# A change to a kernel

A Trainium2 kernel in Tile. Each change is traced through the code before it is run; then its result is given, and at the end why.

## The inputs

From the reference program:

~~~python
D_MODEL = 1024
BATCH = 1
SEQ = 2048
DEPTH = 1
CHUNK = 64
D_MIX = 2 * D_MODEL
SSD_WIDTH = D_MIX // 2
SSD_HEAD_DIM = 64
SSD_HEADS = SSD_WIDTH // SSD_HEAD_DIM
SSD_GROUPS = 2
SSD_STATE = 128
SSD_CONV = 4
SSD_XBC = SSD_WIDTH + 2 * SSD_GROUPS * SSD_STATE
ML_WIDTH = D_MIX - SSD_WIDTH
ML_HEADS = 8
ML_HEAD_DIM = ML_WIDTH // ML_HEADS
ML_CONV = 4
IN_COLS = (SSD_WIDTH + SSD_XBC + SSD_HEADS) + (4 * ML_WIDTH + 2 * ML_HEADS)
MOE_GROUPS = 4
EXPERTS_PER_GROUP = 8
N_EXPERTS = MOE_GROUPS * EXPERTS_PER_GROUP
TOP_K = 2
D_EXPERT = D_MODEL // 2
EPS = 1e-6
STAB_INIT = -1e30
kernel_name = "hybrid_ssd_mlstm_hiermoe_block"
_drawn_inputs = setup_inputs
def setup_inputs(seed: int = 0) -> dict:
    key = jax.random.key(seed)
    ks = jax.random.split(key, 26)
    nrm = lambda k, s, sc: jax.random.normal(k, s, jnp.float32) * sc
    dt0 = jnp.exp(jax.random.uniform(ks[6], (DEPTH, SSD_HEADS), jnp.float32, math.log(1e-3), math.log(1e-1)))
    return {
        "x": jax.random.normal(ks[0], (BATCH, SEQ, D_MODEL), jnp.float32),
        "norm1_w": 1.0 + nrm(ks[1], (DEPTH, D_MODEL), 0.02),
        "w_in": nrm(ks[2], (DEPTH, D_MODEL, IN_COLS), D_MODEL ** -0.5),
        "ssd_conv_w": nrm(ks[3], (DEPTH, SSD_CONV, SSD_XBC), SSD_CONV ** -0.5),
        "ssd_conv_b": nrm(ks[4], (DEPTH, SSD_XBC), 0.02),
        "ssd_dt_bias": dt0 + jnp.log(-jnp.expm1(-dt0)),
        "ssd_a_log": jnp.log(jax.random.uniform(ks[5], (DEPTH, SSD_HEADS), jnp.float32, 1.0, 16.0)),
        "ssd_d": 1.0 + nrm(ks[7], (DEPTH, SSD_HEADS), 0.1),
        "ssd_norm_w": 1.0 + nrm(ks[8], (DEPTH, SSD_WIDTH), 0.02),
        "ml_conv_w": nrm(ks[9], (DEPTH, ML_CONV, 2 * ML_WIDTH), ML_CONV ** -0.5),
        "ml_conv_b": nrm(ks[10], (DEPTH, 2 * ML_WIDTH), 0.02),
        "ml_i_bias": nrm(ks[11], (DEPTH, ML_HEADS), 0.1),
        "ml_f_bias": 3.0 + 3.0 * jax.random.uniform(ks[12], (DEPTH, ML_HEADS), jnp.float32),
        "ml_norm_w": 1.0 + nrm(ks[13], (DEPTH, ML_WIDTH), 0.02),
        "w_out": nrm(ks[14], (DEPTH, D_MIX, D_MODEL), D_MIX ** -0.5),
        "norm2_w": 1.0 + nrm(ks[15], (DEPTH, D_MODEL), 0.02),
        "router_g_w": nrm(ks[16], (DEPTH, D_MODEL, MOE_GROUPS), D_MODEL ** -0.5),
        "router_g_b": nrm(ks[17], (DEPTH, MOE_GROUPS), 0.01),
        "router_e_w": nrm(ks[18], (DEPTH, D_MODEL, N_EXPERTS), D_MODEL ** -0.5),
        "router_e_b": nrm(ks[19], (DEPTH, N_EXPERTS), 0.01),
        "exp_w_gate": nrm(ks[20], (DEPTH, N_EXPERTS, D_MODEL, D_EXPERT), D_MODEL ** -0.5),
        "exp_w_up": nrm(ks[21], (DEPTH, N_EXPERTS, D_MODEL, D_EXPERT), D_MODEL ** -0.5),
        "exp_w_down": nrm(ks[22], (DEPTH, N_EXPERTS, D_EXPERT, D_MODEL), D_EXPERT ** -0.5),
        "norm_f_w": 1.0 + nrm(ks[23], (D_MODEL,), 0.02),
    }
def setup_inputs(seed=0):
    import zlib
    import numpy as np
    out = dict(_drawn_inputs(seed))
    spreads = {}
    factors = {'ssd_norm_w': 10.332,
     'ml_conv_b': 4.011,
     'ml_i_bias': 64.0,
     'ml_norm_w': 16.059,
     'router_g_b': 28.155,
     'router_e_b': 19.045,
     'norm_f_w': 8.469,
     'norm2_w': 4.923}
    for name, (base, spread) in spreads.items():
        noise = np.random.default_rng([zlib.crc32(name.encode()), seed]).standard_normal(out[name].shape)
        drawn = base * np.exp(spread * noise) if base else spread * noise
        out[name] = __import__('jax').numpy.asarray(drawn.astype(out[name].dtype))
    for name, factor in factors.items():
        out[name] = (out[name] * factor).astype(out[name].dtype)
    return out
~~~

## The kernel

This version passes the check below. Parts that the changes do not touch are left out, as marked.

~~~python
from contextlib import ExitStack
from itertools import chain, islice
import concourse.bass as bass
import concourse.tile as tile
from concourse import mybir
from concourse._compat import with_exitstack
F32 = mybir.dt.float32
F32R = mybir.dt.float32r
I32 = mybir.dt.int32
U32 = mybir.dt.uint32
AF = mybir.ActivationFunctionType
OP = mybir.AluOpType
PSUM = bass.MemoryType.PSUM
DRAM = bass.MemoryType.DRAM
D = 1024
S = 2048
T = 512
NB = S // T
L = 128
NC = T // L
KD = D // 128
SH = 16
MH = 8
NE = 32
ASIDE = (4, 5, 6, 7, 24, 25, 26, 27)
NG = 4
FE = 512
EPS = 1e-6
NEG = -1e30
Z0, X0, B0, DT0, Q0, K0, V0, O0, I0 = 0, 1024, 2048, 2560, 2576, 3600, 4624, 5648, 6672
KSCALE = 128 ** -0.5
# ... lines 32 to 37 stand in the diff
def bc(ap, shape):
    return ap.to_broadcast(shape)
@with_exitstack
def hybrid_block_kernel(ctx, tc, x, norm1_w, w_in, ssd_conv_w, ssd_conv_b, ssd_dt_bias, ssd_a_log,
                        ssd_d, ssd_norm_w, ml_conv_w, ml_conv_b, ml_i_bias, ml_f_bias, ml_norm_w,
                        w_out, norm2_w, router_g_w, router_g_b, router_e_w, router_e_b,
                        exp_w_gate, exp_w_up, exp_w_down, norm_f_w, out, nblk=NB, dbg=None):
    nc = tc.nc
    V, A, G, PE = nc.vector, nc.scalar, nc.gpsimd, nc.tensor
    dbg = dbg or {}
    consts = ctx.enter_context(tc.tile_pool(name="consts", bufs=1))
    dram = ctx.enter_context(tc.tile_pool(name="dram", bufs=1, space=DRAM))
    x1d = dram.tile([S, D], F32, name="x1d")
    rx, mx = ExitStack(), ExitStack()
    rt = rx.enter_context(tc.tile_pool(name="rt", bufs=1, side="right"))
    ps_s = ctx.enter_context(tc.tile_pool(name="ps_s", bufs=2, space=PSUM))
    ps_y = ctx.enter_context(tc.tile_pool(name="ps_y", bufs=2, space=PSUM))
    pers = mx.enter_context(tc.tile_pool(name="pers", bufs=1))
    hp = mx.enter_context(tc.tile_pool(name="hp", bufs=2))
    ring = mx.enter_context(tc.tile_pool(name="ring", bufs=6))
    blk = mx.enter_context(tc.tile_pool(name="blk", bufs=1))
    gcol = mx.enter_context(tc.tile_pool(name="gcol", bufs=2))
    wp = mx.enter_context(tc.tile_pool(name="wp", bufs=2))
    tmp = mx.enter_context(tc.tile_pool(name="tmp", bufs=2))
    ps_acc = mx.enter_context(tc.tile_pool(name="ps_acc", bufs=4, space=PSUM))
    def sc(shape, name):
        return ps_s.tile(shape, F32, name=name, tag="sc")
    def x_load(b):
        xt = []
        for i in range(4):
            if i % 2 == 0:
                xi = ring.tile([128, 2, D], F32, name="xi", tag="ring")
            nc.sync.dma_start(xi[:, i % 2, :], x[b * T + i * 128:b * T + i * 128 + 128, :])
            xt.append(xi[:, i % 2, :])
        return xt
    x0 = x_load(0)
    it = tmp.tile([128, 128], I32, name="it", tag="ta")
# ... lines 75 to 90 stand in the diff
    eio = consts.tile([128, NE], F32, name="eio")
    G.iota(eio, pattern=[[1, NE]], base=0, channel_multiplier=0, allow_small_or_imprecise_dtypes=True)
    gio = consts.tile([128, NE], F32, name="gio")
    G.iota(gio, pattern=[[1, NG], [0, NE // NG]], base=0, channel_multiplier=0,
           allow_small_or_imprecise_dtypes=True)
    tio = consts.tile([128, S // 128], F32, name="tio")
    G.iota(tio, pattern=[[128, S // 128]], base=0, channel_multiplier=1, allow_small_or_imprecise_dtypes=True)
    lst = dram.tile([NE * S, 8], I32, name="lst")
    ohs = consts.tile([128, NE], F32, name="ohs")
# ... lines 100 to 110 stand in the diff
    CW_S, CW_M, CB_S, CB_M, N1, NS, NM, N2 = 0, 48, 112, 124, 140, 148, 156, 164
    if True:
        rows = tmp.tile([128, 2, 128], F32, name="rows", tag="th", bufs=3)
        V.memset(rows, 0.0)
        def prow(at, src, n):
            r, j = at % 124, at // 124
            G.dma_start(rows[r:r + n, j, :], src)
        prow(CW_S, ssd_conv_w.rearrange("k (t p) -> (k t) p", p=128), 48)
        prow(CW_M, ml_conv_w.rearrange("k (t p) -> (k t) p", p=128), 64)
        prow(CB_S, ssd_conv_b.rearrange("o (t p) -> (o t) p", p=128), 12)
        prow(CB_M, ml_conv_b.rearrange("o (t p) -> (o t) p", p=128), 16)
        prow(N1, norm1_w.rearrange("o (t p) -> (o t) p", p=128), 8)
        prow(NS, ssd_norm_w.rearrange("o (t p) -> (o t) p", p=128), 8)
        prow(NM, ml_norm_w.rearrange("o (t p) -> (o t) p", p=128), 8)
        prow(N2, norm2_w.rearrange("o (t p) -> (o t) p", p=128), 8)
        for j, w in ((0, 124), (1, 48)):
            pp = sc([128, 128], "pp")
            PE.transpose(pp[:, :w], rows[:w, j, :], ident[:w, :w])
            V.tensor_copy(pcol[:, j * 124:j * 124 + w], pp[:, :w])
        V.tensor_scalar(pcol[:, 0:N1], pcol[:, 0:N1], 0.5, None, op0=OP.mult)
        V.tensor_scalar(pcol[:, NM:NM + 8], pcol[:, NM:NM + 8], 0.5, None, op0=OP.mult)
        def brow(dst, src):
            nc.sync.dma_start(dst, src.to_broadcast([128, src.shape[1]]))
        brow(gb[:, 0:16], ssd_dt_bias)
        brow(gb[:, 16:24], ml_i_bias)
        brow(gb[:, 24:32], ml_f_bias)
        brow(dco, ssd_d)
        brow(coef[:, 0:16], ssd_a_log)
        A.activation(coef[:, 0:16], coef[:, 0:16], AF.Exp)
        V.memset(coef[:, 16:24], 1.0)
        V.tensor_scalar(coef, coef, -1.0, None, op0=OP.mult)
        wgr = tmp.tile([128, KD, 32], F32, name="wgr", tag="cacc")
        w3 = w_in.rearrange("(k p) c -> p k c", p=128)
        nc.sync.dma_start(wgr[:, :, 0:16], w3[:, :, DT0:DT0 + 16])
        nc.sync.dma_start(wgr[:, :, 16:32], w3[:, :, I0:I0 + 16])
        for k in range(KD):
            n1 = pcol[:, N1 + k:N1 + k + 1]
            A.activation(wg[:, k, 0:32], wgr[:, k, :], AF.Copy, scale=n1)
            V.scalar_tensor_tensor(wg[:, k, 32:64], wgr[:, k, :], n1, wg[:, k, 0:32].bitcast(F32), op0=OP.mult,
# ... lines 150 to 154 left out
        for k in range(KD):
# ... lines 156 to 158 left out
        V.tensor_scalar(s, v.bitcast(I32), 1, None, op0=OP.arith_shift_right)
# ... lines 160 to 172 left out
    def rsqrt(pool, o, v, n):
        for _ in rsqrt_steps(pool, o, v, n):
            pass
    hist = pers.tile([128, 28, 3], F32, name="hist")
    G.memset(hist, 0.0)
    st = pers.tile([128, 2, T], F32, name="st")
    G.memset(st, 0.0)
    cst = pers.tile([128, MH, 129], F32, name="cst")
    G.memset(cst, 0.0)
    mlast = pers.tile([8, 1], F32, name="mlast")
# ... lines 183 to 185 left out
    br1 = pers.tile([128, T], F32R, name="br1")
    V.tensor_copy(br1, zro)
    br2 = pers.tile([64, T], F32R, name="br2")
    V.tensor_copy(br2, zro[0:64])
    def split(hi, lo, src, w=None):
# ... lines 191 to 197 left out
    def wpieces(w, r0, nk, c0, scale=None):
        for kp in range(nk // 2):
            raw = wp.tile([128, 2, T], F32, name="raw", tag="raw")
            a = r0 + kp * 256
            loads.append(nc.sync.dma_start(raw, w[a:a + 256, c0:c0 + T].rearrange("(k p) c -> p k c", p=128)))
# ... lines 203 to 208 left out
    def accs():
        return [ps_acc.tile([128, T], F32, name="acc", tag="acc") for _ in range(4)]
    def product(kind, w, r0, nk, c0, src, scale=None, side=iter(())):
        acc = accs()
        ps = wpieces(w, r0, nk, c0, scale)
        for k0 in range(0, nk, 2):
            two = [next(ps), next(ps)]
            for i in range(4):
# ... lines 217 to 226 left out
                with tc.issue_after(mm.ins):
                    next(side, None)
# ... lines 229 to 249 left out
        V.scalar_tensor_tensor(dest, t, 1.0, a, op0=OP.add, op1=OP.mult)
    def spaced(steps, first, every=1):
        for _ in range(first):
            yield
        for _ in steps:
            for _ in range(every):
                yield
    def whole(steps):
        for _ in steps:
            pass
    def h_prep(xt, hs):
# ... lines 261 to 263 left out
        two = [[hp.tile([128, 4, T], F32R, name=n, tag=n) for n in ("hh", "hl")] for q in range(2)]
        hs += [[t[:, k % 4, :] for t in two[k // 4]] for k in range(KD)]
        for i in range(4):
            junk = tmp.tile([128, T], F32, name="junk", tag="th", bufs=3)
            for n in range(2):
                A.activation(junk, xt[i][:, n * T:n * T + T], AF.Square, accum_out=ssq[:, i, n:n + 1])
        V.tensor_tensor(sst, ssq[:, :, 0], ssq[:, :, 1], op=OP.add)
        V.tensor_scalar(sst, sst, 1.0 / D, EPS, op0=OP.mult, op1=OP.add)
# ... lines 272 to 285 left out
    def gates1(hs, to):
        gp = ps_y.tile([64, T], F32, name="gp", tag="py")
        for k in range(KD):
            for n in range(2):
                PE.matmul(gp, wg[:, k, :], hs[k][n], start=k + n == 0, stop=k + n == KD)
# ... lines 291 to 295 left out
        for c in range(NC):
            PE.matmul(gt[:, c, :], gs[:, c * L:c * L + L], selg, start=True, stop=True)
        yield
        gg = gcol.tile([128, NC, 32], F32, name="gg")
        V.tensor_tensor(gg, gt, bc(gb[:, None, :], [128, NC, 32]), op=OP.add)
# ... lines 301 to 305 left out
        A.activation(sy, sy, AF.Exp, scale=-1.0)
        sd = rt.tile([128, NC, 24], F32, name="sd")
        V.tensor_scalar(sd, sy, 2.0, None, op0=OP.add)
        V.reciprocal(sd, sd)
        V.tensor_tensor(sy, sy, sd, op=OP.mult)
        V.tensor_tensor(sd, sy, sy, op=OP.mult)
        sq = rt.tile([128, NC, 24], F32, name="sq")
        V.tensor_scalar(sq, sd, 1.0 / 17, None, op0=OP.mult)
        for d in (15, 13, 11, 9, 7, 5, 3):
            V.scalar_tensor_tensor(sq, sq, 1.0 / d, sd, op0=OP.add, op1=OP.mult)
        V.scalar_tensor_tensor(sq, sq, 1.0, sy, op0=OP.add, op1=OP.mult)
        V.tensor_scalar(sa, sa, 0.0, None, op0=OP.max)
        dt = gcol.tile([128, NC, 24], F32, name="dt")
        V.scalar_tensor_tensor(dt, sq, 2.0, sa, op0=OP.mult, op1=OP.add)
        ad = gcol.tile([128, NC, 24], F32, name="ad")
        V.tensor_tensor(ad, dt, bc(coef[:, None, :], [128, NC, 24]), op=OP.mult)
        to += [gg, dt, ad]
    def gates2(gg, dt, ad, to):
        cp = sc([128, 2, NC * 24], "cp")
        adf = ad.rearrange("p c h -> p (c h)")
        PE.matmul(cp[:, 0, :], tri, adf, start=True, stop=True)
# ... lines 327 to 331 left out
        eacs = gcol.tile([128, NC, SH], F32, name="eacs")
        A.activation(eacs, cum[:, :, 0:16], AF.Exp)
        etot = gcol.tile([128, NC, SH], F32, name="etot")
        A.activation(etot, tot[:, :, 0:16], AF.Exp)
        dec = gcol.tile([128, NC, SH], F32, name="dec")
# ... lines 337 to 373 left out
    def route_half(n, x1, r, alloc):
# ... lines 375 to 379 left out
        for i in range(5):
            if i < 4:
                junk = alloc([128, T], F32, name="junk", tag="th", bufs=3)
                A.activation(junk, x1[:, i, n * T:n * T + T], AF.Square, accum_out=r["s2"][:, i, n:n + 1])
# ... lines 384 to 397 left out
    def route(b, r):
        sq = rt.tile([128, 4], F32, name="rsq")
# ... lines 400 to 402 left out
        V.tensor_tensor(sq, r["s2"][:, :, 0], r["s2"][:, :, 1], op=OP.add)
        V.tensor_scalar(sq, sq, 1.0 / D, EPS, op0=OP.mult, op1=OP.add)
        rsqrt(rt, r2, sq, 4)
# ... lines 406 to 418 left out
        V.tensor_reduce(pg, ge, axis=mybir.AxisListType.X, op=OP.add)
        V.reciprocal(pg, pg)
        em = rt.tile([128, 4, NE], F32, name="em", tag="em")
        V.tensor_tensor(em, bc(gio[:, None, :], [128, 4, NE]), bc(gi[:, :, None], [128, 4, NE]), op=OP.is_equal)
# ... lines 423 to 434 left out
        V.tensor_scalar(sm, ex, 1.0, None, op0=OP.add)
# ... lines 436 to 438 left out
        oh = rt.tile([128, 2, 4, NE], F32, name="oh")
        for n in range(2):
            V.tensor_tensor(oh[:, n], bc(eio[:, None, :], [128, 4, NE]), bc(ei[:, :, n:n + 1], [128, 4, NE]),
                            op=OP.is_equal)
        ob = rt.tile([128, 4, NE], F32, name="ob", tag="em")
        V.tensor_tensor(ob, oh[:, 0], oh[:, 1], op=OP.add)
        pre = rt.tile([128, 5, NE], F32, name="pre")
# ... lines 446 to 448 left out
        pr = sc([128, 4, NE], "pr")
# ... lines 450 to 454 left out
        for n in range(2):
            V.tensor_tensor(oh[:, n], oh[:, n], pr, op=OP.mult)
            V.tensor_reduce(rk[:, :, n], oh[:, n], axis=mybir.AxisListType.X, op=OP.add)
        sl = rt.tile([128, 4, 2], I32, name="sl")
        V.scalar_tensor_tensor(sl, ei, float(S), rk, op0=OP.mult, op1=OP.add)
        tk = tio[:, 4 * b:4 * b + 4]
        key = rt.tile([128, 4, 2], F32, name="key")
        V.tensor_scalar(key, rk, 256.0, float(NE), op0=OP.is_ge, op1=OP.mult)
        V.tensor_tensor(key, key, ei, op=OP.add)
        en = rt.tile([128, 4, 2, 8], I32, name="ent")
        G.memset(en, 0)
        ef = en.bitcast(F32)
# ... lines 467 to 470 left out
        V.tensor_copy(en[:, :, :, 0], bc(tk[:, :, None], [128, 4, 2]))
        V.tensor_copy(ef[:, :, :, 2], gt)
        V.tensor_copy(ef[:, :, :, 3], bc(r2[:, :, None], [128, 4, 2]))
        if b == nblk - 1:
            pc = sc([1, NE], "pcnt")
            PE.matmul(pc, ones[:, 0:1], ohs, start=True, stop=True)
            V.tensor_scalar(cnt[:, 0:NE], pc, 63.0, None, op0=OP.add)
            V.tensor_scalar(cnt[:, NE:2 * NE], pc, 127.0, None, op0=OP.add)
            V.tensor_reduce(cnt[:, 2 * NE:], cnt[:, NE:2 * NE], axis=mybir.AxisListType.X, op=OP.max)
            V.tensor_scalar(cnt[:, 0:NE], cnt[:, 0:NE], 6, None, op0=OP.arith_shift_right)
            V.tensor_scalar(cnt[:, NE:], cnt[:, NE:], 7, None, op0=OP.arith_shift_right)
        return (last, lexp), en, sl
    def enlist(en, sl, i, n):
        d = G.indirect_dma_start(out=lst, out_offset=bass.IndirectOffsetOnAxis(ap=sl[:, i, n:n + 1], axis=0),
                                 in_=en[:, i, n, :], in_offset=None)
        for o in scat[1:]:
            tc.declare_no_dep(d.ins, o.ins, reason="other entries")
        after(d, scat[:1])
        scat.append(d)
# ... lines 490 to 502 left out
    def routed(b, x1, rs):
        yield from route_half(1, x1, rs, tmp.tile)
        _, en, sl = route(b, rs)
        todo.extend((en, sl, i, n) for i in range(4) for n in range(2))
# ... lines 507 to 511 left out
    def moe(x1, rs):
        me = ExitStack()
        wr_ = me.enter_context(tc.tile_pool(name="m_raw", bufs=RAW, reuse_waits="tile"))
        wk = me.enter_context(tc.tile_pool(name="m_w", bufs=WK, reuse_waits="tile"))
        pa = me.enter_context(tc.tile_pool(name="m_pa", bufs=4, space=PSUM, reuse_waits="tile"))
        seq = [i % NG * (NE // NG) + i // NG for i in range(NE)]
        def piece(raw, *subs):
            hi = wk.tile([128, 2, T], F32R, name="hi", tag="hi")
# ... lines 520 to 527 left out
        def load(w, e, r, c):
            raw = wr_.tile([128, 2, T], F32, name="mraw", tag="mraw")
            w = w[e] if isinstance(e, int) else w[bass.ds(e, 1)].rearrange("o r c -> (o r) c")
            loads.append(nc.sync.dma_start(raw, w[r:r + 256, c:c + T].rearrange("(k p) c -> p k c", p=128)))
            return raw
        def up_pieces(e):
            for kp in range(KD // 2):
                for w in (exp_w_gate, exp_w_up):
                    yield piece(load(w, e, kp * 256, 0), V)
        def down_pieces(e):
            for n in range(2):
                for fp in range(2):
                    yield piece(load(exp_w_down, e, fp * 256, n * T), V, G)
        def stream():
            yield from up_pieces(seq[0])
            for i, e in enumerate(seq):
                if i + 1 < NE:
                    yield from up_pieces(seq[i + 1])
                yield from down_pieces(e)
        ahead, rest = [], stream()
        def feed(n, side=iter(())):
            for _ in range(n):
                ahead.extend(islice(rest, 1))
                for _ in range(SIDE):
                    next(side, None)
        def pull(n):
            feed(n - len(ahead))
            w = ahead[:n]
            del ahead[:n]
            return w
        with tc.tile_pool(name="m_r", bufs=2, side="right", reuse_waits="tile") as mr:
            whole(route_half(1, x1, rs, mr.tile))
            whole(scaled(x1, mr.tile))
            whole(stores(x1d, S - T, x1))
            last, en, sl = route(nblk - 1, rs)
            for i in range(4):
                for n in range(2):
                    enlist(en, sl, i, n)
        with tc.issue_after(last[0].ins), tc.issue_after(last[1].ins):
            feed(FIRST)
        rx.close()
        mp = me.enter_context(tc.tile_pool(name="m_x", bufs=2, reuse_waits="tile"))
# ... lines 570 to 576 stand in the diff
            V.memset(t, 0.0)
        def gather(dst, src, en):
            return G.indirect_dma_start(out=dst, out_offset=None, in_=src,
                                        in_offset=bass.IndirectOffsetOnAxis(ap=en[:, 0:1], axis=0),
                                        bounds_check=S - 1, oob_is_err=False)
        def pair(n, name):
            return [mp.tile([128, n, 128], F32R, name=name + p) for p in "hl"]
        def turn(dst, src):
            hi, lo = dst
            for q in range(hi.shape[1] // 4):
                p = sc([128, 4, 128], "mt")
                for k in range(4):
                    PE.transpose(p[:, k, :], src[:, (4 * q + k) * 128:(4 * q + k) * 128 + 128], ident)
                split(hi[:, 4 * q:4 * q + 4, :], lo[:, 4 * q:4 * q + 4, :], p)
        def entry(at):
            en = mp.tile([128, 8], I32, name="en", bufs=10)
            after(nc.sync.dma_start(en, lst[at, :]), scat)
            return en
        def passes(p, x, k, w, first, last):
            for n, (a, ww) in enumerate(((x[0], w[0]), (x[1], w[0]), (x[0], w[1]))):
                PE.matmul(p, a[:, k, :], ww, start=first and n == 0, stop=last and n == 2)
        def up(t, x, w, k0):
            for i, ww in enumerate(w):
                k = k0 + i // 2
                passes(pas[t][i % 2], x, k, ww, k == 0, k == KD - 1)
        def both(p, x, k, w, first, last):
            one = [(p, x[0][:, k, :], w[0]), (p[0:64], x[0][:, k, 0:64], w[1])]
            for n, (o, a, ww) in enumerate(one[::-1] if last else one):
                PE.matmul(o, a, ww, start=first and n == 0, stop=last and n == 1)
        def up_half(x, w, k0):
            for i, ww in enumerate(w):
                k = k0 + i // 2
                both(pas[1][i % 2], x, k, ww, k == 0, k == KD - 1)
        def act_half(h, en):
            rs = en.bitcast(F32)[0:64, 3:4]
            u = mp.tile([64, T], F32, name="u", bufs=1)
            pg, pu = pas[1]
            A.copy(h[0:64], pg[64:128])
            A.activation(u, pu[64:128], AF.Copy, scale=rs)
            V.tensor_tensor(h[0:64], pg[0:64], h[0:64], op=OP.add)
            V.scalar_tensor_tensor(u, pu[0:64], rs, u, op0=OP.mult, op1=OP.add)
            A.activation(h[0:64], h[0:64], AF.Silu, scale=rs)
            G.tensor_tensor(h[0:64], u, h[0:64], op=OP.mult)
        def turn_half(dst, src, n):
            p = sc([128, n, 64], "mt")
# ... lines 622 to 628 stand in the diff
            for g in range(2):
                V.scalar_tensor_tensor(pv, pys[n][64 * g:64 * g + 64], en.bitcast(F32)[0:64, 2:3], pv,
                                       op0=OP.mult, op1=OP.add)
        def act(t, h, en):
# ... lines 633 to 667 stand in the diff
            u = pull(4)
            return [p[k] for i in range(0, 4, 2) for k in range(2) for p in u[i:i + 2]]
        def pull_down():
            return [p for u in pull(2) for p in u]
        def more(n, side=iter(())):
            feed(min(n, WK - len(ahead)), side)
        order = ExitStack()
        order.enter_context(tc.manual_schedule())
        ens, ns, xs, hs, ht = {}, {}, {}, {}, {}
        def entries(i):
            ens[i] = [entry(slice(seq[i] * S + t * 128, seq[i] * S + t * 128 + 128)) for t in range(2)]
            ns[i] = nc.values_load(cnt[0:1, seq[i]:seq[i] + 1], engines=ENGS, min_val=0, max_val=S // 64)
        def fetch(i):
            d = gather(xgs[0], x1d, ens[i][0])
            with tc.If(ns[i] > 2):
                gather(xgs[1], x1d, ens[i][1])
            return d
        feed(START - FIRST)
        entries(0)
# ... lines 687 to 693 stand in the diff
            with tc.If(ns[0] < 4) as c:
                turn_half(xs[0][1], xgs[1], KD)
            with c.Else():
                turn(xs[0][1], xgs[1])
        n = len(loads)
        more(WK)
        after(loads[n], [d])
        fetch(1)
# ... lines 702 to 798 stand in the diff
            for e in range(NE):
                nt = nc.values_load(cnt[0:1, NE + e:NE + e + 1], min_val=0, max_val=S // 128)
                with tc.If(nt > 2):
                    wu = list(up_pieces(e))
                    wu = [p[k] for i in range(0, KD, 2) for k in range(2) for p in wu[i:i + 2]]
                    wd = [p for u in down_pieces(e) for p in u]
                    with tc.For_i(2, nt, 1) as t:
                        en = entry(bass.ds(t * 128 + e * S, 128))
                        gather(xgs[0], x1d, en)
                        x, h, hp = pair(KD, "x"), mp.tile([128, T], F32, name="h"), pair(4, "h")
# ... lines 809 to 822 stand in the diff
    g1, gate, side, store = [], [], iter(()), iter(())
    whole(gates1(hs, g1))
    whole(gates2(*g1, gate))
    for b in range(nblk):
        t0 = b * T
        dt, cum, eacs, etot, dec, vs, enm = gate
        def hsrc(k, hs=hs):
            return hs[k]
        acc = product("c", w_in, 0, KD, B0, hsrc, N1, side)
        whole(side)
        bn, ct, cbm = [], [], []
        bt = []
        for j in range(4):
            g = j % 2
            if j < 2:
                t = tmp.tile([128, T], F32, name="bt", tag="m", bufs=3)
                bt.append(t)
            else:
                t = blk.tile([128, T], F32, name="ct%d" % g)
                ct.append(t)
            conv(acc[j], 8 + j, t)
        def bc_turn():
            for g in range(2):
                p = sc([128, NC, 128], "tb")
                for c in range(NC):
                    PE.transpose(p[:, c, :], bt[g][:, c * L:c * L + L], ident)
                t = blk.tile([128, NC, 128], F32, name="bn%d" % g)
                A.copy(t, p)
                bn.append(t)
                yield
                p = sc([128, NC, L], "cb")
                for c in range(NC):
                    s = slice(c * L, c * L + L)
                    PE.matmul(p[:, c, :], bt[g][:, s], ct[g][:, s], start=True, stop=True)
                t = blk.tile([128, NC, L], F32, name="cbm%d" % g)
                V.tensor_tensor(t, p, bc(tri[:, None, :], [128, NC, L]), op=OP.mult)
                cbm.append(t)
                yield
        def ssd_x(g, side=iter(())):
            acc = product("c", w_in, 0, KD, X0 + g * T, hsrc, N1, side)
            whole(side)
            xs = ring.tile([128, NC, T], F32, name="xs", tag="ring")
            for j in range(4):
# ... lines 866 to 870 left out
                A.copy(xs[:, :, j * 128:j * 128 + 128], p)
            return xs
# ... lines 873 to 876 left out
        def ssd_scan(g, xs):
            hg = slice(8 * g, 8 * g + 8)
            for half in range(2):
                py = [ps_y.tile([128, T], F32, name="py", tag="py") for _ in range(2)]
                xd = []
                for ci in range(2):
                    c = 2 * half + ci
                    t = tmp.tile([128, T], F32, name="xd", tag="ta")
                    G.tensor_tensor(v64(t), v64(xs[:, c, :]), h64(dt[:, c, hg]), op=OP.mult)
                    xd.append(t)
                for q in range(4):
                    ar = sc([128, 2, 2, L], "ar")
                    sg = tmp.tile([128, 2, 2, L], F32, name="sg", tag="sg")
                    for j in range(2):
                        h = 8 * g + 2 * q + j
                        PE.matmul(ar[:, j], bc(selA[:, h:h + 1], [128, 128]),
                                  br1[:, half * 256:half * 256 + 256], start=True, stop=True)
                        for ci in range(2):
                            c = 2 * half + ci
                            V.scalar_tensor_tensor(sg[:, j, ci], ar[:, j, ci], cum[:, c, h:h + 1], neg,
# ... lines 897 to 899 left out
                    V.tensor_tensor(m.rearrange("p j c l -> p j (c l)"), sg.rearrange("p j c l -> p j (c l)"),
                                    bc(cbm[g][:, 2 * half:2 * half + 2].rearrange("p c l -> p (c l)")[:, None, :],
# ... lines 902 to 906 left out
                for ci in range(2):
                    c = 2 * half + ci
# ... lines 909 to 919 left out
                    G.tensor_tensor(v64(xs[:, c, :]), v64(xs[:, c, :]), h64(dco[:, hg]), op=OP.mult)
                    G.tensor_tensor(xs[:, c, :], xs[:, c, :], y, op=OP.add)
# ... lines 922 to 934 left out
        x1 = rt.tile([128, 4, D], F32, name="x1")
        def out_quarter(u, mh, ml, halves=(0, 1), side=iter(())):
            for n in halves:
                acc = product("t", w_out, u * T, 4, n * T, lambda k: (mh[:, k], ml[:, k]), side=side)
# ... lines 939 to 941 left out
        def ssd_gate(g, xs):
            acc = product("t", w_in, 0, KD, Z0 + g * T, hsrc, N1)
            sy2 = gcol.tile([128, 4], F32, name="sy2")
            for i in range(4):
# ... lines 946 to 949 left out
                V.tensor_tensor(xs[:, i, :], xs[:, i, :], z, op=OP.mult)
                A.activation(t, xs[:, i, :], AF.Square, accum_out=sy2[:, i:i + 1])
# ... lines 952 to 954 left out
            for i in range(4):
                V.tensor_scalar(xs[:, i, :], xs[:, i, :], ry[:, i:i + 1], None, op0=OP.mult)
        def ssd_turn(g, xs, m):
            return transposed(lambda c, j: xs[:, c, j * 128:j * 128 + 128], NS + 4 * g, m)
        def ml_qk(c0, ct0, u, side=iter(())):
            dst = ring.tile([128, 4, T], F32, name="qk", tag="ring")
            acc = product("c", w_in, 0, KD, c0 + u * T, hsrc, N1, side)
            whole(side)
# ... lines 963 to 965 left out
        def ml_v(u):
            v = ring.tile([128, NC, 4, 129], F32, name="v", tag="ring")
            G.memset(v[:, :, :, 128:129], 1.0)
            acc = product("t", w_in, 0, KD, V0 + u * T, hsrc, N1)
# ... lines 970 to 972 left out
        def ml_scan(u, q, k, v):
            for j in range(4):
                hd = 4 * u + j
                ub = sc([128, NC, L], "ub")
                PE.matmul(ub, bc(selA[:, 16 + hd:17 + hd], [128, 128]), br1, start=True, stop=True)
                sg = tmp.tile([128, NC, L], F32, name="msg", tag="sg")
                for c in range(NC):
                    V.scalar_tensor_tensor(sg[:, c], ub[:, c], vs[:, c, hd:hd + 1], neg, op0=OP.add, op1=OP.min)
# ... lines 981 to 988 left out
                PE.matmul(ib, bc(selB[:, hd:hd + 1], [64, 128]), br2, start=True, stop=True)
# ... lines 990 to 1033 left out
        def ml_gate(u, v, side=iter(())):
            acc = product("t", w_in, 0, KD, O0 + u * T, hsrc, N1, side)
            whole(side)
# ... lines 1037 to 1043 left out
        if b == 0:
            pad = tmp.tile([128, 32, 8], I32, name="pad", tag="th", bufs=3)
            G.memset(pad, 0)
            G.memset(pad[:, :, 0:1], S)
            scat.append(G.dma_start(lst.rearrange("(p a b) w -> p a (b w)", p=128, b=32),
                        bc(pad.rearrange("p b w -> p (b w)")[:, None, :], [128, NE * S // 128 // 32, 256])))
        hs, g1, gate, m0, m1, rs = [], [], [], [], [], {}
# ... lines 1051 to 1068 left out
        more = b + 1 < nblk
        if more:
# ... lines 1071 to 1073 left out
        side = ml_out(1, v1, m1)
        if more:
            side = chain(h_prep(xt, hs), side, gates1(hs, g1))
        out_quarter(2, *m0, side=side)
        whole(side)
        side = iter(())
        if more:
            side = gates2(*g1, gate)
        out_quarter(3, *m1, halves=(0,), side=side)
        whole(side)
        side = route_half(0, x1, rs, tmp.tile)
        out_quarter(3, *m1, halves=(1,), side=side)
        whole(side)
        store = stores(out, t0, x1)
        if more:
            store = chain(store, scaled(x1, tmp.tile), stores(x1d, t0, x1))
        else:
            whole(store)
        if "x1" in dbg:
            nc.sync.dma_start(dbg["x1"][t0:t0 + T, :].rearrange("(i p) d -> p i d", p=128), x1)
        if more:
            side = routed(b, x1, rs)
# ... lines 1096 to 1101 left out
def kernel(**inputs):
# ... lines 1103 to 1107 left out
    for name in _INS:
# ... lines 1109 to 1112 left out
        args.append(nc.dram_tensor(f"in_{name}_dram", a.shape, mybir.dt.from_np(a.dtype), kind="ExternalInput").ap())
    args.append(nc.dram_tensor("out_0_dram", (S, D), F32, kind="ExternalOutput").ap())
# ... lines 1115 to 1117 left out
    return _np.asarray(r.results[0]["out_0_dram"]).reshape(1, S, D)
~~~

## The check

Each version is built for the chip and then run in the instruction-level simulator with its race detector on. The run must end, and the outputs must be finite and agree with the reference within bounds. A version can fail by a data race, a semaphore race, a deadlock, NaN or inf, wrong values, a read of memory that it has not written, or a refusal by the build. The simulator fills memory that was never written with NaN and refuses most reads of bytes that still belong to an earlier tile. Tile gives a tile its slot at its first write; tiles of one tag take their slots in the order in which the code first writes them, while other ready work may be reordered; a deadlock over slots is found when the kernel is built. The race detector takes semaphore waits and drains, with what follows from them, as order. Queue order serves between TensorE's matmuls and transposes, except in the row-tile case below; on another engine it does not order a compute instruction's write after an earlier compute instruction's read, whatever the distance. It also counts as data races, when nothing orders them, two engines on one PSUM bank and 32-partition quadrant, reads included; two matmuls from different row tiles of one tiling mode into one bank and quadrant; and two Pool instructions in which different Q7 cores both read or both write the same 16 partitions, the cores being counted from each operand's start partition. A wait on an engine's compute instruction covers its earlier compute instructions. Most reads of SBUF or PSUM bytes last written under another tensor's name are refused, padding included.

## Change 1, to the kernel above

~~~diff
--- before.py
+++ after.py
@@ -32,6 +32,7 @@
 RAW, WK = 6, 14
 ENGS = (mybir.EngineType.PE, mybir.EngineType.Activation, mybir.EngineType.DVE, mybir.EngineType.Pool)
 SIDE = 4
+ORDER = 'EABN3PQVHK3CXa2D1dY1eSF1g1T'
 FEED = 3, 1, 1, 1, 2, 4
 FIRST, START = 5, 10
 WB = 5
@@ -75,16 +76,16 @@
     G.iota(it, pattern=[[1, 128]], base=0, channel_multiplier=-1)
     ident = consts.tile([128, 128], F32, name="ident")
     V.tensor_scalar(ident, it, 0.0, None, op0=OP.is_equal)
-    tri = consts.tile([128, 128], F32, name="tri")
+    tri = pers.tile([128, 128], F32, name="tri")
     V.tensor_scalar(tri, it, 0.0, None, op0=OP.is_ge)
-    neg = consts.tile([128, 128], F32, name="neg")
+    neg = pers.tile([128, 128], F32, name="neg")
     V.tensor_scalar(neg, tri, 1.0, -NEG, op0=OP.subtract, op1=OP.mult)
     ones = consts.tile([128, 128], F32, name="ones")
     V.memset(ones, 1.0)
-    selA = consts.tile([128, 24], F32R, name="selA")
+    selA = pers.tile([128, 24], F32R, name="selA")
     V.tensor_tensor(selA[:, 0:16], ident[:, 0:16], ident[:, 32:48], op=OP.add)
     V.tensor_tensor(selA[:, 16:24], ident[:, 64:72], ident[:, 96:104], op=OP.add)
-    selB = consts.tile([64, 8], F32R, name="selB")
+    selB = pers.tile([64, 8], F32R, name="selB")
     V.tensor_tensor(selB, ident[0:64, 0:8], ident[0:64, 32:40], op=OP.add)
     tris = consts.tile([128, 128], F32, name="tris")
     V.tensor_scalar(tris, it, 0.0, None, op0=OP.is_gt)
@@ -100,11 +101,11 @@
     V.memset(ohs, 0.0)
     cnt = consts.tile([1, 2 * NE + 1], I32, name="cnt")
     pcol = consts.tile([128, 172], F32, name="pcol")
-    gb = consts.tile([128, 32], F32, name="gb")
-    coef = consts.tile([128, 24], F32, name="coef")
-    dco = consts.tile([128, SH], F32, name="dco")
-    wg = consts.tile([128, KD, 64], F32R, name="wg")
-    selg = consts.tile([64, 32], F32, name="selg")
+    gb = pers.tile([128, 32], F32, name="gb")
+    coef = pers.tile([128, 24], F32, name="coef")
+    dco = pers.tile([128, SH], F32, name="dco")
+    wg = pers.tile([128, KD, 64], F32R, name="wg")
+    selg = pers.tile([64, 32], F32, name="selg")
     V.tensor_tensor(selg, ident[0:64, 0:32], ident[0:64, 32:64], op=OP.add)
     wr = consts.tile([128, KD, 36], F32, name="wr")
     rb = consts.tile([128, 36], F32, name="rb")
@@ -570,7 +571,8 @@
         nf = mp.tile([128, D], F32, name="nf", bufs=1)
         nc.sync.dma_start(nf, norm_f_w.to_broadcast([128, D]))
         xgs = [mp.tile([128, D], F32, name="xg%d" % t, bufs=1) for t in range(2)]
-        pvs = [mp.tile([128, D], F32, name="pv%d" % t, bufs=1) for t in range(2)]
+        pvs = [[mp.tile([128, D], F32, name="pv%d" % t, tag="pv%d%d" % (t, q), bufs=1) for t in range(2)]
+               for q in range(2)]
         pas = [[pa.tile([128, T], F32, name="%s%d" % (n, t), bufs=1) for n in ("pg", "pu")] for t in range(2)]
         pys = [ps_y.tile([128, T], F32, name="pyd%d" % t, tag="py") for t in range(2)]
         for t in xgs:
@@ -622,7 +624,7 @@
             for k in range(n):
                 PE.transpose(p[:, k, :], src[0:64, k * 128:k * 128 + 128], ident[0:64, 0:64])
             split(dst[0][:, :, 0:64], dst[0][:, :, 64:128], p)
-        def down_half(h, w, n, en):
+        def down_half(pvs, h, w, n, en):
             for f, ww in enumerate(w):
                 both(pys[n], h, f, ww, f == 0, f == 3)
             pv = pvs[1][0:64, n * T:n * T + T]
@@ -633,35 +635,35 @@
             rs = en.bitcast(F32)[:, 3:4]
             A.activation(h, pas[t][0], AF.Silu, scale=rs)
             V.scalar_tensor_tensor(h, pas[t][1], rs, h, op0=OP.mult, op1=OP.mult)
-        def down(t, h, w, n, en):
+        def down(pvs, t, h, w, n, en):
             for f, ww in enumerate(w):
                 passes(pys[n], h, f, ww, f == 0, f == 3)
             pv = pvs[t][:, n * T:n * T + T]
             V.scalar_tensor_tensor(pv, pys[n], en.bitcast(F32)[:, 2:3], pv, op0=OP.mult, op1=OP.add)
-        def square(t, sq):
-            o = mp.tile([128, D], F32, name="junk", bufs=1)
+        def square(pvs, t, sq):
+            o = mp.tile([128, D], F32, name="o", bufs=2)
             A.activation(o, pvs[t], AF.Square, accum_out=sq[:, t:t + 1])
         def norm(r, sq):
             v = mp.tile([128, 2], F32, name="v")
             V.tensor_scalar(v, sq, 1.0 / D, EPS, op0=OP.mult, op1=OP.add)
             yield
             yield from rsqrt_steps(mp, r, v, 2)
-        def put(t, en, r):
+        def put(pvs, t, en, r):
             ef = en.bitcast(F32)
-            o = mp.tile([128, D], F32, name="o")
+            o = mp.tile([128, D], F32, name="o", bufs=2)
             A.activation(o, nf, AF.Identity, scale=ef[:, 4:5], bias=ef[:, 5:6])
             k = mp.tile([128, 1], F32, name="k")
             V.tensor_scalar(k, r[:, t:t + 1], ef[:, 4:5], ef[:, 5:6], op0=OP.mult, op1=OP.add)
-            V.scalar_tensor_tensor(o, pvs[t], k, o, op0=OP.mult, op1=OP.mult)
+            V.scalar_tensor_tensor(pvs[t], pvs[t], k, o, op0=OP.mult, op1=OP.mult)
             return G.indirect_dma_start(out=out, out_offset=bass.IndirectOffsetOnAxis(ap=en[:, 0:1], axis=0),
-                                        in_=o, in_offset=None, bounds_check=S - 1, oob_is_err=False)
+                                        in_=pvs[t], in_offset=None, bounds_check=S - 1, oob_is_err=False)
         puts = []
         def apart(i, d):
             for j, o in puts:
                 if i - j < NG:
                     tc.declare_no_dep(d.ins, o.ins, reason="rows of other groups")
         def puti(i, t, r):
-            d = put(t, ens[i][t], r)
+            d = put(pvs[i % 2], t, ens[i][t], r)
             apart(i, d)
             puts.append((i, d))
         def pull_up():
@@ -687,7 +689,7 @@
         entries(1)
         d = fetch(0)
         xs[0] = [pair(KD, "x") for t in range(2)]
-        for t in pvs:
+        for t in pvs[0] + pvs[1]:
             G.memset(t, 0.0)
         turn(xs[0][0], xgs[0])
         with tc.If(ns[0] > 2):
@@ -702,97 +704,101 @@
         sqs = [mp.tile([128, 2], F32, name="sq%d" % p, bufs=1) for p in range(2)]
         for t in sqs:
             V.memset(t, 1.0)
-        for i in range(NE + 1):
-            j, cur, nxt, late = i - 1, i < NE, i + 1 < NE, i > 0
-            if i + 2 < NE:
-                entries(i + 2)
-            if nxt:
+        def parts(i):
+            j, p = i - 1, (i - 1) % 2
+            late, cur = i > 0, i < NE
+            if i + 1 < NE:
                 xs[i + 1] = [pair(KD, "x") for t in range(2)]
-            if cur:
-                w = pull_up()
-                up(0, xs[i][0], w, 0)
-                with tc.If(ns[i] > 2):
-                    with tc.If(ns[i] < 4) as c:
-                        up_half(xs[i][1], w, 0)
+            w, wd, r = [], [], []
+            def whole_or_half(k, full, half):
+                with tc.If(ns[k] > 2):
+                    with tc.If(ns[k] < 4) as c:
+                        half()
                     with c.Else():
-                        up(1, xs[i][1], w, 0)
-            if late:
+                        full()
+            def upper(t, q):
+                if t == 0:
+                    w[:] = pull_up()
+                    up(0, xs[i][0], w, q)
+                else:
+                    whole_or_half(i, lambda: up(1, xs[i][1], w, q), lambda: up_half(xs[i][1], w, q))
+            def second():
+                def full():
+                    up(1, xs[i][1], w, KD // 2)
+                    act(1, hs[i][1], ens[i][1])
+                def half():
+                    up_half(xs[i][1], w, KD // 2)
+                    act_half(hs[i][1], ens[i][1])
+                whole_or_half(i, full, half)
+            def turn_h():
                 ht[j] = [pair(4, "h") for t in range(2)]
                 turn(ht[j][0], hs[j][0])
-                with tc.If(ns[j] > 2):
-                    with tc.If(ns[j] < 4) as c:
-                        turn_half(ht[j][1], hs[j][1], 4)
-                    with c.Else():
-                        turn(ht[j][1], hs[j][1])
-            if i > 1:
-                r = mp.tile([128, 2], F32, name="r")
-                side = norm(r, sqs[i % 2])
-                more(FEED[0], side)
-                whole(side)
-                puti(i - 2, 0, r)
-                with tc.If(ns[i - 2] > 2):
-                    puti(i - 2, 1, r)
-            else:
-                more(FEED[0])
-            if late:
-                apart(j, gather(pvs[0], out, ens[j][0]))
-                with tc.If(ns[j] > 2):
-                    apart(j, gather(pvs[1], out, ens[j][1]))
-            if cur:
-                w = pull_up()
-                up(0, xs[i][0], w, KD // 2)
-                if nxt:
-                    turn(xs[i + 1][0], xgs[0])
+            def act0():
                 hs[i] = [mp.tile([128, T], F32, name="h") for t in range(2)]
                 act(0, hs[i][0], ens[i][0])
-            more(FEED[1])
-            if cur:
+            def turn_x():
+                turn(xs[i + 1][0], xgs[0])
+            def downer(n):
+                wd.extend(pull_down())
+                down(pvs[p], 0, ht[j][0], wd[4 * n:], n, ens[j][0])
+            def down_second():
+                def full():
+                    for n in range(2):
+                        down(pvs[p], 1, ht[j][1], wd[4 * n:4 * n + 4], n, ens[j][1])
+                def half():
+                    for n in range(2):
+                        down_half(pvs[p], ht[j][1], wd[4 * n:4 * n + 4], n, ens[j][1])
+                whole_or_half(j, full, half)
+            def square1():
+                with tc.If(ns[j] > 2):
+                    square(pvs[p], 1, sqs[p])
+            def norms(k):
+                r.append(mp.tile([128, 2], F32, name="r"))
+                weave.append(norm(r[0], sqs[k % 2]))
+            def put1(k):
+                with tc.If(ns[k] > 2):
+                    puti(k, 1, r[0])
+            def rows():
+                apart(i, gather(pvs[i % 2][0], out, ens[i][0]))
                 with tc.If(ns[i] > 2):
-                    with tc.If(ns[i] < 4) as c:
-                        up_half(xs[i][1], w, KD // 2)
-                        act_half(hs[i][1], ens[i][1])
-                    with c.Else():
-                        up(1, xs[i][1], w, KD // 2)
-                        act(1, hs[i][1], ens[i][1])
-            more(FEED[2])
-            if late:
-                wd = pull_down()
-                down(0, ht[j][0], wd, 0, ens[j][0])
-            if nxt:
-                with tc.If(ns[i + 1] > 2):
-                    with tc.If(ns[i + 1] < 4) as c:
-                        turn_half(xs[i + 1][1], xgs[1], KD)
-                    with c.Else():
-                        turn(xs[i + 1][1], xgs[1])
-            more(FEED[3])
-            if late:
-                wd += pull_down()
-                down(0, ht[j][0], wd[4:], 1, ens[j][0])
-                square(0, sqs[j % 2])
-                if not cur:
-                    r = mp.tile([128, 2], F32, name="r")
-                    whole(norm(r, sqs[j % 2]))
-                    puti(j, 0, r)
-            if i + 2 < NE:
-                fetch(i + 2)
-            more(FEED[4])
-            if late:
-                with tc.If(ns[j] > 2):
-                    with tc.If(ns[j] < 4) as c:
-                        for n in range(2):
-                            down_half(ht[j][1], wd[4 * n:4 * n + 4], n, ens[j][1])
-                    with c.Else():
-                        for n in range(2):
-                            down(1, ht[j][1], wd[4 * n:4 * n + 4], n, ens[j][1])
-                    if not cur:
-                        square(1, sqs[j % 2])
-                        r = mp.tile([128, 2], F32, name="r")
-                        whole(norm(r, sqs[j % 2]))
-                        puti(j, 1, r)
-            more(FEED[5])
-            if late and cur:
-                with tc.If(ns[j] > 2):
-                    square(1, sqs[j % 2])
+                    apart(i, gather(pvs[i % 2][1], out, ens[i][1]))
+            return dict(
+                E=(i + 2 < NE, lambda: entries(i + 2)), F=(i + 2 < NE, lambda: fetch(i + 2)),
+                A=(cur, lambda: upper(0, 0)), B=(cur, lambda: upper(1, 0)), C=(cur, lambda: upper(0, KD // 2)),
+                D=(cur, second), a=(cur, act0), X=(i + 1 < NE, turn_x),
+                Y=(i + 1 < NE, lambda: whole_or_half(i + 1, lambda: turn(xs[i + 1][1], xgs[1]),
+                                                     lambda: turn_half(xs[i + 1][1], xgs[1], KD))),
+                H=(late, turn_h), K=(late, lambda: whole_or_half(j, lambda: turn(ht[j][1], hs[j][1]),
+                                                               lambda: turn_half(ht[j][1], hs[j][1], 4))),
+                d=(late, lambda: downer(0)), e=(late, lambda: downer(1)), g=(late, down_second),
+                S=(late, lambda: square(pvs[p], 0, sqs[p])), T=(late, square1),
+                N=(i > 1, lambda: norms(i)), P=(i > 1, lambda: puti(i - 2, 0, r[0])), Q=(i > 1, lambda: put1(i - 2)),
+                V=(cur, rows), n=(not cur, lambda: norms(j)), p=(not cur, lambda: puti(j, 0, r[0])),
+                q=(not cur, lambda: put1(j)))
+        weave = []
+        for i in range(NE + 1):
+            todo_ = parts(i)
+            for c in ORDER:
+                if c.isdigit():
+                    for _ in range(min(int(c), WK - len(ahead))):
+                        feed(1)
+                        for _ in range(SIDE):
+                            if weave:
+                                next(weave[0], None)
+                else:
+                    if c in "PQpq":
+                        for x in weave:
+                            whole(x)
+                        weave.clear()
+                    ok, f = todo_[c]
+                    if ok:
+                        f()
+            if i == NE:
+                for c in "npq":
+                    if c == "p":
+                        for x in weave: whole(x)
+                        weave.clear()
+                    todo_[c][1]()
         order.close()
         nmax = nc.values_load(cnt[0:1, 2 * NE:2 * NE + 1], min_val=0, max_val=S // 128)
         with tc.If(nmax > 2):
@@ -809,14 +815,14 @@
                         turn(x, xgs[0])
                         up(0, x, wu, 0)
                         act(0, h, en)
-                        gather(pvs[0], out, en)
+                        gather(pvs[0][0], out, en)
                         turn(hp, h)
                         for n in range(2):
-                            down(0, hp, wd[4 * n:4 * n + 4], n, en)
+                            down(pvs[0], 0, hp, wd[4 * n:4 * n + 4], n, en)
                         r = mp.tile([128, 2], F32, name="r")
-                        square(0, sqs[0])
+                        square(pvs[0], 0, sqs[0])
                         whole(norm(r, sqs[0]))
-                        put(0, en, r)
+                        put(pvs[0], 0, en, r)
         me.close()
     hs = []
     whole(h_prep(x0, hs))
~~~

### Trace

1. Hunks in order:
- `ORDER` is added as a string of phase letters and feed digits.
- `tri`, `neg`, `selA`, `selB`, `gb`, `coef`, `dco`, `wg` and `selg` move from `consts` to `pers`.
- `pvs` becomes two sets of two [128, D] tiles, tags `pv00` to `pv11`.
- `down`, `down_half`, `square` and `put` take `pvs`. `square` shares tag `o`, and `put` writes its result in place in `pvs[t]` and scatters from there.
- The memset covers four tiles.
- The loop body becomes `parts(i)`, a dictionary of closures run in `ORDER`. Row gathers move from expert j to expert i, and feeds move.
- The tail uses `pvs[0]`.

2. Moved constants. `pers` opens before their first write, and it belongs to `mx`. Does the expert phase read any of them? The printed expert code reads `ident`, `nf`, `cnt`, `ones`, `ohs`, `gio`, `eio` and `tio`, none of which moved. The rank matmuls in `route` (lines 450 to 454) and the close of `mx` are left out. No printed line reads a moved tile late.

3. Space, in bytes per partition. Weights, taking one `hi` and one `lo` per piece: 14 × 8192 = 114688. `mraw`: 6 × 4096 = 24576.
- `mp`: `nf` 4096, `xg` 8192, `pv` 16384, `x` pairs 16384, `h` pairs 8192, `h` 4096, `u` 2048, `o` 8192. That is 67584, plus about 800 of small tiles.
- Printed `consts` that remain: about 4272.

The sum is about 211920 against about 208 KiB (224 − 16). The change itself adds 8192 for `pv` and takes away 4096 for `junk` and 3616 for the moved tiles, so it nets +480. The total is tight, but it fits on what is printed.

4. Row order through `out`. Both experts of a token lie in one group (`em` masks by `gio` against `gi`), and `seq` puts members of a group NG = 4 trips apart. `V` at trip i gathers for expert i after puts up to i−2. `apart` drops edges only where `i - j < NG`, so the edge to the put of i−4 stays. The value needed has landed.

5. `pvs` reuse. At trip i, `P` and `Q` scatter from `pvs[(i-2) % 2]`, then `V` gathers into `pvs[i % 2]`, the same set. This is a plain tracked write after read. At trip i, `d`, `e`, `g` and `S` use `pvs[(i-1) % 2]`, gathered one trip before. Padding rows skip the gather and hold finite values from the memset; `put` multiplies them by zeros, assuming zero entries there as `G.memset(pad, 0)` writes. No NaN arises.

6. `norms` at the last trip. At i = 32, `N` makes `r[0]` from `sqs[0]` (expert 30), and `P`, `Q` read it. Then `n` appends an unused `r[1]` and recomputes `r[0]` from `sqs[1]` (expert 31). `p` and `q` read `r[0]` afterwards. The values are right.

7. Slots of `x` and `h`. `xs[i+1][0]` is first written at `X`, after `C`, the last reader of `xs[i][0]`. `xs[i+1][1]` is written at `Y`, after `D`. `ht[j]` at `H`, `K` follows the previous trip's `e`, `g`. `hs[i]` at `a`, `D` follows `H`, `K`. Entries: i−2 to i+2 is five pairs, exactly the ten buffers. All of these close.

8. Slots of the weight pieces. `hi = wk.tile([128, 2, T], F32R, name="hi", tag="hi")` comes from a pool with `bufs=WK`, 14. A piece stays live after `pull` until its last matmul. The cap `min(int(c), WK - len(ahead))` counts only `ahead`, not pulled pieces still to be read. Can the live count pass 14?

First the old loop. Trip 0 enters with 14 ahead (5 + 5, then `more(WK)`).
- First `pull_up`: 10. `FEED[0]` = 3: 13. Second `pull_up`: 9, with 4 held for `up(1, xs[i][1], w, KD // 2)`. `FEED[1]` = 1: 10 + 4 = 14 live.
- On a later trip, before the second tile's `down`: 8 ahead, `FEED[4]` = 2, so 10 + 4 = 14 live.

The old feeds meet the limit exactly and never pass it.

9. The new loop, trip 0, `EABN3PQVHK3CXa2D...`.
- `A` pulls 4: 10 ahead. `B` is their last reader.
- First `3`: 13. Second `3`: min(3, 1) = 1, so 14.
- `C` pulls 4: 10 ahead, 4 held. `up(0, xs[i][0], w, q)` reads them, and `second` at `D` reads them again through `up(1, xs[i][1], w, KD // 2)` or `up_half`.
- `2`: min(2, 4) = 2. Live before the feed: 10 + 4 = 14, all slots taken. The first new piece needs a 15th.

The only slots that could come free are those of the four held pieces, whose last readers are in `D`, written after the feed. The second new piece would make 16.

10. The same holds on later trips. Trip 1 starts at 14: `A` 10, `3` 13, `3` 14, `C` 10 + 4 held, `2` again asks for two more. Past `D`: `1` gives 13, `d` leaves 11 + 2, `1` gives 12 + 2 = 14, `e` leaves 10 + 4, and the `1` before `g` asks for a 15th slot while `g` has yet to read all four down pieces. The excess is certain on every trip with full feeds, independent of the data, since the `If` on `ns[i] > 2` is emitted always.

11. Could the scheduler move `D` ahead of the feed? The loop runs under `order.enter_context(tc.manual_schedule())`, entered before the loop and closed only by `order.close()` after it, so the written order is what is asked for. `D` is also a conditional block scheduled as one unit, and it holds VectorE and ScalarE work (`act`, `act_half`) beside the matmuls. The piece's write, on an engine that also runs in that block, stands before it and waits for a release that stands after it. With the written order kept, that is a cycle: the write waits for the slot, the slot for the reads in `D`, and `D` for its turn after the write. The exact behaviour of `manual_schedule` is not printed, so some doubt remains.

12. Weighing. Numbers, row order, `pvs` reuse and the end of `norms` hold. Space is close to the limit, with a net growth of only 480 bytes. The slot overrun in steps 9 and 10 is met on the first trip and does not depend on timing. The forecast is that the build finds a deadlock over the `hi` slots; the remaining doubt is whether the builder may lift `D` over the blocked feed.

Verdict before the run: it deadlocks (chance of passing: 20 in 100).

### Result

The version deadlocked.

~~~text
DeadlockException: Deadlock detected!
Tile mraw_18864 (needed by I-18865, InstDMACopy from kernel.py::532) is waiting for a slot of tag 'mraw' (without tag= or offset=, a tile's tag is its name) of pool 'm_raw' (bufs=6); all of that tag's slots are held by mraw_18654, mraw_18661, mraw_18719, mraw_18752, mraw_18852, mraw_18858.
Tile hi_18656 (needed by I-18658, InstTensorCopy from kernel.py::522) is waiting for a slot of tag 'hi' (without tag= or offset=, a tile's tag is its name) of pool 'm_w' (bufs=14); all of that tag's slots are held by hi_18311, hi_18339, hi_18345, hi_18351, hi_18357, hi_18363, hi_18459, hi_18465, hi_18471, hi_18477, hi_18581, hi_18587, hi_18593, hi_18607.
If the tiles on a line above must be live at the same time, raise bufs= for their tag or give some of them another tag.
  line 1121, in kernel: with tile.TileContext(nc) as tc:
~~~

## Trying a fix

Steps 8 to 10 found it: `hi_18656` is the piece beyond the 14 slots of `m_w`; `mraw_18864` waits behind it on six held `mraw` slots. The cap must count pulled pieces. Separately, `apart` drops the edge between the in-place scatter at i-2 and the gather into the same `pvs`.

~~~diff
--- before.py
+++ after.py
@@ -661,5 +661,5 @@
         def apart(i, d):
             for j, o in puts:
-                if i - j < NG:
+                if i - j < NG and i - j != 2:
                     tc.declare_no_dep(d.ins, o.ins, reason="rows of other groups")
         def puti(i, t, r):
@@ -777,9 +777,11 @@
                 q=(not cur, lambda: put1(j)))
         weave = []
+        held = 0
+        spans = dict(A=4, B=-4, C=4, D=-4, d=2, e=2, g=-4)
         for i in range(NE + 1):
             todo_ = parts(i)
             for c in ORDER:
                 if c.isdigit():
-                    for _ in range(min(int(c), WK - len(ahead))):
+                    for _ in range(min(int(c), WK - len(ahead) - held)):
                         feed(1)
                         for _ in range(SIDE):
@@ -794,4 +796,5 @@
                     if ok:
                         f()
+                        held += spans.get(c, 0)
             if i == NE:
                 for c in "npq":
~~~

Live pieces never exceed 14: trip 0 skips the `2` and ends with 14 ahead, trip 1 ends with 10, and later trips feed 12 and pull 12, touching 14 exactly before `D`. No pull finds too few. The edges kept at distance 2 point backwards, so they add waits but no cycle. Space is unchanged; the near-full SBUF and the left-out readers of the moved constants are the remaining risks. Chance of passing: 76 in 100.

The patched version passed the check.

The pass confirms that counting `held` closes the slot deadlock, so the patch cures it. The edit in `apart` was not tested alone, and no run showed a race there. Its edge also binds puts two experts apart and the other tile of a set, more order than the shared `pvs` needs. The patched version was not run on a chip. "later trips feed 12 and pull 12" fails at the end: trip 31 feeds 6, trip 32 none.

## Why change 1 failed

The rule, from `pull`, the slot pool and the written order kept under `manual_schedule`: pieces in `ahead` plus pulled pieces with a reader still to come must not exceed `bufs`. Before the change, the fixed digits of `FEED` together with the cap kept that sum within the slots; the cap by `ahead` alone did not.

A second rule comes from the code, not from a run: a dependency may be dropped only where neither instruction writes bytes that the other reads or writes, or where something else already orders them. The reason "rows of other groups" covers `out`, but since the change the scatter for expert i-2 also reads the `pvs` tile that the gather for expert i, at `V` of the same trip, writes. Before it, the scatter read its own tile `o`.

On a chip. The build stops while the instructions are being ordered, so no program exists and nothing reaches a chip.

The trace in hindsight. Steps 8 to 10 decided it, and their counts recompute.

Step 5 is false in "This is a plain tracked write after read": `V` calls `apart`, and i − (i−2) = 2 < 4 drops the edge to exactly that scatter. Step 12 rests on this where it counts `pvs` reuse among the things that hold. Step 5 is also false in "hold finite values from the memset": a row used by an earlier expert of that set holds that expert's in-place `put` result, which is still no NaN source on the printed lines.

Step 11 left open whether `D` could be lifted over the blocked feed; the result settles that it was not. Steps 2 and 3 rested partly on left-out lines; the patched version shows that the moved constants and the space hold.

To carry over. When a loop with a prefetch list is reordered, recount at each feed the pieces still listed plus those pulled but not yet read by their last consumer, against the tag's `bufs`. When a result moves into a shared tile, check again every dependency that was declared away.
